# A change to a kernel

A Trainium2 kernel in Tile for eight cores. Each change is traced through the code before it is run; then its result is given, and at the end why.

## The inputs

From the reference program:

~~~python
D_MODEL = 1024
BATCH = 1
SEQ = 1024
DEPTH = 1
ATT_HEADS = 8
ATT_QK_DIM = 64
ATT_V_DIM = 2 * ATT_QK_DIM
ATT_QK_WIDTH = ATT_HEADS * 2 * ATT_QK_DIM
ATT_WIDTH = ATT_HEADS * ATT_V_DIM
Q_BLOCK = 128
REL_BUCKETS = 32
REL_MAX_DIST = 128
SSM_INNER = 2 * D_MODEL
SSM_HEAD_DIM = 64
SSM_HEADS = SSM_INNER // SSM_HEAD_DIM
SSM_GROUPS = 8
SSM_HEADS_PER_GROUP = SSM_HEADS // SSM_GROUPS
SSM_STATE = 128
SSM_CONV = 4
SSM_CHUNK = 256
SSM_CONV_DIM = SSM_INNER + 2 * SSM_GROUPS * SSM_STATE
N_BRANCH = 2
EPS = 1e-6
SPLITS = (ATT_QK_WIDTH, ATT_QK_WIDTH, ATT_WIDTH, ATT_WIDTH,
          SSM_INNER, SSM_CONV_DIM, SSM_HEADS, N_BRANCH * D_MODEL)
D_IN_PROJ = sum(SPLITS)
SPLIT_IDX = [int(v) for v in np.cumsum(SPLITS)[:-1]]
kernel_name = "hybrid_diffattn_mamba2_gated_parallel"
~~~

The reference program's inputs, by name, type and shape, before any split over the cores:

~~~text
x: bfloat16 [1, 1024, 1024]
g_pre: bfloat16 [1, 1024]
w_in: bfloat16 [1, 1024, 12320]
att_lambda_q1: bfloat16 [1, 64]
att_lambda_k1: bfloat16 [1, 64]
att_lambda_q2: bfloat16 [1, 64]
att_lambda_k2: bfloat16 [1, 64]
att_subln_g: bfloat16 [1, 128]
rel_bias: bfloat16 [32, 8]
conv_w: bfloat16 [1, 4, 4096]
conv_b: bfloat16 [1, 4096]
dt_bias: bfloat16 [1, 32]
a_log: bfloat16 [1, 32]
d_skip: bfloat16 [1, 32]
ssm_norm_g: bfloat16 [1, 2048]
w_att_proj: bfloat16 [1, 1024, 1024]
w_ssm_proj: bfloat16 [1, 2048, 1024]
w_out: bfloat16 [1, 1024, 1024]
g_post: bfloat16 [1, 1024]
~~~

## The kernel

This version passes the check below.

~~~python
import math
import ml_dtypes
import numpy as np
import concourse.bass as bass
from concourse import mybir
from concourse.kernels.custom_comms.mesh import tile_mesh_alltoall_device
from concourse.libnrt import PhysicalAddress, logical_to_physical_core_id
from concourse.replica_groups import get_dma_mask_from_physical
BF = mybir.dt.bfloat16
F32 = mybir.dt.float32
AF = mybir.ActivationFunctionType
OP = mybir.AluOpType
AX = mybir.AxisListType
GROUPS = [list(range(8))]
EPS = 1e-6
NEG = -1e30
P = 128
LAMBDA_INIT = 0.8 - 0.6 * math.exp(-0.3 * 0)
OFF_Q, OFF_K, OFF_V, OFF_G = 0, 1024, 2048, 3072
OFF_Z, OFF_XS, OFF_B, OFF_C = 4096, 6144, 8192, 9216
OFF_DT, OFF_M = 10240, 10272
def input_shard_spec():
    return {}
def _bucket(n):
    nf = np.maximum(n, 1).astype(np.float32)
    large = 16 + (np.log(nf / np.float32(16)) / np.float32(math.log(8.0)) * np.float32(16)).astype(np.int32)
    large = np.minimum(large, 31)
    return np.where(n < 16, n, large)
def _constants():
    i = np.arange(P)
    ident = np.eye(P)
    flip = np.eye(P)[::-1]
    cbm = np.where(i[None, :] >= i[:, None], 0.25, 0.0)
    neg = np.where(i[None, :] >= i[:, None], 0.0, NEG)
    ones = np.ones((P, P))
    sel = np.zeros((P, 32))
    for r in range(96):
        sel[r, r % 32] = 1.0
    packed = np.concatenate([ident, flip, cbm, neg, ones, sel], axis=1)
    tri = np.where(i[None, :] >= i[:, None], 1.0, 0.0)
    packed32 = np.concatenate([tri, np.ones((P, P))], axis=1)
    m = np.arange(384)
    dist = 255 - m
    oh = np.zeros((33, 384))
    ok = dist >= 0
    b = _bucket(np.maximum(dist, 0))
    oh[b[ok], m[ok]] = 1.0
    oh[31, ok] -= 1.0
    oh[32, ~ok] = NEG
    return (
        packed.astype(np.float32).astype(ml_dtypes.bfloat16),
        packed32.astype(np.float32),
        oh.astype(np.float32).astype(ml_dtypes.bfloat16),
    )
def _routes(arm):
    me = arm.logical % 8
    base = arm.logical - me
    res = []
    for r in range(8):
        phys = logical_to_physical_core_id(base + r, arm.node_id_4)
        res.append((PhysicalAddress.from_phys(phys), get_dma_mask_from_physical(int(arm) % 128, phys)))
    return me, res
def _gather0(tc, every, mine, pieces):
    with tc.collective(replica_groups=GROUPS, shared_outs=[every], sems=7) as cc:
        for arm in tc.SwitchCoreId([mybir.EngineType.Pool], n=128):
            me, routes = _routes(arm)
            if me:
                pa, mask = routes[0]
                for a, b in pieces:
                    cc.remote_dma_fused([bass.RemoteDMATransfer(
                        dma_engine_mask=mask,
                        src=mine[:, a:b],
                        dst=bass.Dst(every[:, me, a:b], rid=pa.rid, pnc=pa.pnc, write_sem=cc.sems[me - 1].sem),
                    )])
            else:
                cc.wait_entry_barrier(synchronizes=[every])
                for r in range(1, 8):
                    cc.wait_inc(cc.sems[r - 1], len(pieces) * bin(routes[r][1]).count("1"), acquire=[every[:, r, :]])
def kernel(tc, ins, outs):
    nc = tc.nc
    ins = {k: v[:] for k, v in ins.items()}
    pid = nc.partition_id()
    V, S, G, T = nc.vector, nc.scalar, nc.gpsimd, nc.tensor
    cbf_np, cf_np, oh_np = _constants()
    cbf_d = nc.inline_tensor(cbf_np, name="cbf")
    cf_d = nc.inline_tensor(cf_np, name="cf")
    oh_d = nc.inline_tensor(oh_np, name="oh")
    gvec_d = nc.dram_tensor("gvec", [1, 384], BF)
    x = ins["x"][0]
    w_in = ins["w_in"][0]
    out = outs[0][0]
    with (
        tc.sbuf_pool(name="cst", bufs=1) as cst,
        tc.sbuf_pool(name="wk", bufs=2) as wk,
        tc.psum_pool(name="ps", bufs=2) as ps,
        tc.psum_pool(name="ps1", bufs=1) as ps1,
        tc.psum_pool(name="ps4", bufs=4) as ps4,
    ):
        def mm(name="mm"):
            return ps.tile([P, 512], F32, name=name, tag="mm")
        def sm(shape, dt=F32, name="sm"):
            return ps1.tile(shape, dt, name=name, tag="sm")
        def tp(shape, dt=BF, name="tp"):
            return ps1.tile(shape, dt, name=name, tag="tp")
        with tc.block(schedule_with_timeline_sim=True):
            order = tc.manual_schedule(engines={mybir.EngineType.SP, mybir.EngineType.Pool})
            order.__enter__()
            SP, POOL = mybir.EngineType.SP, mybir.EngineType.Pool
            wr = w_in.rearrange("(k p) n -> p k n", p=P)
            def wslice(off, width):
                return wr[:, :, off:off + 8 * width][:, :, bass.ds(pid * width, width)]
            def crow(ap, off, width):
                return ap[:, off:off + 8 * width][:, bass.ds(pid * width, width)]
            x_sb = cst.tile([P, 8, 1024], BF, name="x_sb", tag="x16")
            gpr = cst.tile([8, P], BF, name="gpr")
            cbf = cst.tile([P, 672], BF, name="cbf")
            ident, flip = cbf[:, 0:128], cbf[:, 128:256]
            cbmask, negm = cbf[:, 256:384], cbf[:, 384:512]
            ones_bf, sel = cbf[:, 512:640], cbf[0:96, 640:672]
            cf = cst.tile([P, 256], F32, name="cf")
            tri, ones_f = cf[:, 0:128], cf[:, 128:256]
            w_big = cst.tile([P, 8, 1284], BF, name="w_big", tag="w20")
            w_q, w_k, w_vgd = w_big[:, :, 0:128], w_big[:, :, 128:256], w_big[:, :, 256:516]
            w_xbc, w_z = w_big[:, :, 516:1028], w_big[:, :, 1028:1284]
            rows = cst.tile([32, P], BF, name="rows")
            relc = cst.tile([33, 1], BF, name="relc")
            oh = cst.tile([33, 384], BF, name="oh")
            mhalf = cst.tile([P, 8], F32, name="mhalf")
            qz = cst.tile([P, 2, 1024], BF, name="qz", tag="qz4")
            lamv = cst.tile([P, 4, 64], BF, name="lamv")
            brow = cst.tile([P, 12], BF, name="brow")
            cbrow = cst.tile([P, 512], BF, name="cbrow")
            uT = cst.tile([P, 4, 1027], BF, name="uT", tag="u8")
            gsb = cst.tile([1, 384], BF, name="gsb")
            hank = cst.tile([P, 256], BF, name="hank")
            w_m = [cst.tile([P, 8, 1024], BF, name=f"w_m{j}", tag="x16" if j == 0 else "w_m1") for j in range(2)]
            w_ssm = cst.tile([P, 16, 1024], BF, name="w_ssm")
            gpost = cst.tile([P, 1024], BF, name="gpost")
            x_own = cst.tile([P, 1024], BF, name="x_own")
            xr = x.rearrange("(i p) d -> p i d", p=P)
            cw, cb_in = ins["conv_w"][0], ins["conv_b"]
            V.memset(relc[:], 1.0)
            V.memset(rows[:], 0.0)
            V.memset(qz[64:128, 0, :], 0.0)
            V.memset(qz[0:64, 1, :], 0.0)
            V.memset(cbrow[:], 0.0)
            V.memset(uT[:, :, 0:3], 0.0)
            for j in range(2):
                nc.scalar.dma_start(out=x_sb[:, j, :], in_=xr[:, j, :])
            G.memset(mhalf[:], -0.5)
            nc.gpsimd.dma_start(out=relc[0:32, :], in_=ins["rel_bias"][:, bass.ds(pid, 1)])
            nc.gpsimd.dma_start(out=rows[8:12, :], in_=crow(cw, 2048, 128))
            nc.gpsimd.dma_start(out=rows[12:16, :], in_=crow(cw, 3072, 128))
            for blk in range(2):
                nc.gpsimd.dma_start(out=rows[4 * blk:4 * blk + 4, :], in_=crow(cw, 0, 256)[:, blk * P:(blk + 1) * P])
            nc.sync.dma_start(out=ident, in_=cbf_d[:, 0:128])
            nc.sync.dma_start(out=oh[:], in_=oh_d[:])
            for j in range(2, 4):
                nc.sync.dma_start(out=x_sb[:, j, :], in_=xr[:, j, :])
            nc.sync.dma_start(out=gpr[:], in_=ins["g_pre"].rearrange("a (b c) -> (a b) c", c=P))
            nc.sync.dma_start(out=w_q, in_=wslice(OFF_Q, 128))
            nc.sync.dma_start(out=w_k, in_=wslice(OFF_K, 128))
            bank = ps1.tile([P, 512], F32, name="bank", tag="sm")
            warm = bank[:, 0:128]
            for j in range(44):
                T.matmul(warm, ident, ident, start=j == 0, stop=j == 43)
            gp_ps = tp([P, 8])
            T.transpose(gp_ps[:], gpr[:], ident[0:8, 0:8])
            gpre = cst.tile([P, 8], F32, name="gpre")
            V.tensor_copy(gpre[:], gp_ps[:])
            gps = bank[0:1, 0:384]
            T.matmul(gps, relc[:], oh[:], start=True, stop=True)
            S.copy(gsb[:], gps)
            for j in range(2):
                nc.sync.dma_start(out=x_sb[:, 4 + 2 * j:6 + 2 * j, :], in_=xr[:, 4 + 2 * j:6 + 2 * j, :])
            nc.sync.dma_start(out=gvec_d[:], in_=gsb[:])
            nc.sync.dma_start(out=w_vgd[:, :, 0:128], in_=wslice(OFF_V, 128))
            nc.sync.dma_start(out=w_vgd[:, :, 128:256], in_=wslice(OFF_G, 128))
            base = gvec_d[:]
            han_ap = bass.AP(base.tensor, base.offset, [[1, P], [1, 256]])
            nc.sync.dma_start(out=hank[:], in_=han_ap)
            nc.sync.dma_start(out=cbf[:, 128:672], in_=cbf_d[:, 128:672])
            for j, nm in enumerate(("dt_bias", "a_log", "d_skip")):
                nc.sync.dma_start(out=brow[:, 4 * j:4 * j + 4], in_=ins[nm][:, bass.ds(pid * 4, 4)].to_broadcast([P, 4]))
            nc.sync.dma_start(out=w_vgd[:, :, 256:260], in_=wslice(OFF_DT, 4))
            nc.sync.dma_start(out=w_xbc[:, :, 384:512], in_=wslice(OFF_C, 128))
            nc.sync.dma_start(out=w_xbc[:, :, 256:384], in_=wslice(OFF_B, 128))
            nc.sync.dma_start(out=w_xbc[:, :, 0:256], in_=wslice(OFF_XS, 256))
            nc.sync.dma_start(out=cbrow[0:1, 0:256], in_=crow(cb_in, 0, 256))
            nc.sync.dma_start(out=cbrow[0:1, 256:384], in_=crow(cb_in, 2048, 128))
            nc.sync.dma_start(out=cbrow[0:1, 384:512], in_=crow(cb_in, 3072, 128))
            nc.sync.dma_start(out=cf[:], in_=cf_d[:])
            nc.sync.dma_start(out=w_z, in_=wslice(OFF_Z, 256))
            nc.sync.dma_start(out=gpost[:], in_=ins["g_post"].to_broadcast([P, 1024]))
            nc.sync.dma_start(out=x_own[:], in_=x[bass.ds(pid * P, P), :])
            for j in range(2):
                nc.sync.dma_start(out=w_m[j][:], in_=wr[:, :, OFF_M + 1024 * j:OFF_M + 1024 * j + 1024])
            for j in range(2):
                nc.sync.dma_start(out=w_ssm[:, 8 * j:8 * j + 8], in_=ins["w_ssm_proj"][0].rearrange("(k p) n -> p k n", p=P)[:, 8 * j:8 * j + 8])
            xss = cst.tile([P, 8], F32, name="xss")
            xrs = cst.tile([P, 8], F32, name="xrs")
            hT = cst.tile([P, 8, 1024], BF, name="hT", tag="h16")
            kT = cst.tile([P, 1024], BF, name="kT")
            v_sb = cst.tile([P, 8, P], BF, name="v_sb")
            gs = cst.tile([P, 8, P], BF, name="gs")
            dtr = cst.tile([P, 8, 4], F32, name="dtr")
            def norm_half(h):
                tiles = [ps4.tile([P, 2, 512], BF, name="tx", tag="S") for _ in range(4)]
                for pair in range(2):
                    i0 = 4 * h + 2 * pair
                    junk = wk.tile([P, 1024], BF, name="junk", tag="p0")
                    S.activation(junk[:], x_sb[:, i0, :], AF.Square, accum_out=xss[:, i0:i0 + 1])
                    junk2 = wk.tile([P, 1024], BF, name="junk2", tag="am")
                    if h:
                        S.activation(junk2[:], x_sb[:, i0 + 1, :], AF.Square, accum_out=xss[:, i0 + 1:i0 + 2])
                    else:
                        V.tensor_tensor_reduce(junk2[:], x_sb[:, i0 + 1, :], x_sb[:, i0 + 1, :], 1.0, 0.0, OP.mult, OP.add, xss[:, i0 + 1:i0 + 2])
                    V.tensor_scalar(xrs[:, i0:i0 + 2], xss[:, i0:i0 + 2], 1.0 / 1024, EPS, OP.mult, OP.add)
                    G.tensor_tensor(xrs[:, i0:i0 + 2], xrs[:, i0:i0 + 2], mhalf[:, 0:2], OP.pow)
                    for i in (i0, i0 + 1):
                        xn = wk.tile([P, 1024], BF, name="xn", tag="p1")
                        V.tensor_scalar(xn[:], x_sb[:, i, :], xrs[:, i:i + 1], None, OP.mult)
                        c = (i % 4) * P
                        for k in range(8):
                            T.transpose(tiles[k // 2][:, k % 2, c:c + P], xn[:, k * P:(k + 1) * P], ident)
                for k in range(8):
                    dst = hT[:, k, h * 512:h * 512 + 512]
                    if k % 3 == 1:
                        S.activation(dst, tiles[k // 2][:, k % 2, :], AF.Copy, scale=gpre[:, k:k + 1])
                    else:
                        V.tensor_scalar(dst, tiles[k // 2][:, k % 2, :], gpre[:, k:k + 1], None, OP.mult)
            def qk_half(h):
                sl = slice(h * 512, h * 512 + 512)
                pq = mm()
                for k in range(8):
                    T.matmul(pq[:], w_q[:, k, :], hT[:, k, sl], start=k == 0, stop=k == 7)
                V.tensor_scalar(qz[0:64, 0, sl], pq[0:64, :], 0.125, None, OP.mult)
                S.mul(qz[64:128, 1, sl], pq[64:128, :], 0.125)
                pk = mm()
                for k in range(8):
                    T.matmul(pk[:], w_k[:, k, :], hT[:, k, sl], start=k == 0, stop=k == 7)
                S.copy(kT[:, sl], pk[:])
            def vgd(i):
                pv = mm()
                for k in range(8):
                    T.matmul(pv[:, 0:260], hT[:, k, i * P:(i + 1) * P], w_vgd[:, k, :], start=k == 0, stop=k == 7)
                S.copy(v_sb[:, i, :], pv[:, 0:128])
                th = wk.tile([P, P], BF, name="thg")
                S.activation(th[:], pv[:, 128:256], AF.Tanh, scale=0.5)
                V.scalar_tensor_tensor(gs[:, i, :], th[:], 1.0, pv[:, 128:256], OP.add, OP.mult)
                V.tensor_tensor(dtr[:, i, :], pv[:, 256:260], brow[:, 0:4], OP.add)
            hTo = cst.tile([P, 8, P], BF, name="hTo")
            oT = cst.tile([P, 8, P], BF, name="oT")
            o_all = cst.tile([P, 8, P], BF, name="o_all")
            y_all = cst.tile([P, 8, 256], BF, name="y_all")
            def attend(i):
                n = (i + 1) * P
                pr = []
                st = wk.tile([P, 16], F32, name="st")
                for c in range(2):
                    pc = wk.tile([P, 1024], BF, name=f"p{c}", tag=f"p{c}")
                    sps = []
                    for a in range(0, n, 512):
                        e = min(n, a + 512)
                        lo = max(a, n - 256)
                        sp = ps4.tile([P, 512], F32, name="sp", tag="S")
                        T.matmul(sp[:, 0:e - a], qz[:, c, i * P:(i + 1) * P], kT[:, a:e], start=True, stop=lo >= e)
                        if lo < e:
                            T.matmul(sp[:, lo - a:e - a], flip, hank[:, 256 - n + lo:256 - n + e], start=False, stop=True)
                        j = 2 * len(sps) + c
                        V.tensor_reduce(st[:, j:j + 1], sp[:, 0:e - a], AX.X, OP.max, negate=True)
                        sps.append((sp, a, e))
                    nm = st[:, c:c + 1]
                    if len(sps) == 2:
                        nm = st[:, 4 + c:5 + c]
                        V.tensor_tensor(nm, st[:, c:c + 1], st[:, 2 + c:3 + c], OP.min)
                    for j, (sp, a, e) in enumerate(sps):
                        q = 6 + 2 * j + c
                        S.activation(pc[:, a:e], sp[:, 0:e - a], AF.Exp, bias=nm, accum_out=st[:, q:q + 1])
                    pr.append(pc)
                s0, s1 = st[:, 6:7], st[:, 7:8]
                if n > 512:
                    V.tensor_tensor(st[:, 10:12], st[:, 6:8], st[:, 8:10], OP.add)
                    s0, s1 = st[:, 10:11], st[:, 11:12]
                V.reciprocal(st[:, 12:13], s1)
                V.scalar_tensor_tensor(st[:, 12:13], st[:, 12:13], s0, nlam, OP.mult, OP.mult)
                am = wk.tile([P, 1024], BF, name="am", tag="am")
                V.scalar_tensor_tensor(am[:, 0:n], pr[1][:, 0:n], st[:, 12:13], pr[0][:, 0:n], OP.mult, OP.add)
                apx = tp([P, 8, P])
                aT = wk.tile([P, 8, P], BF, name="aT")
                for kb in range(i + 1):
                    T.transpose(apx[:, kb, :], am[:, kb * P:(kb + 1) * P], ident)
                S.copy(aT[:, 0:i + 1, :], apx[:, 0:i + 1, :])
                po = bank[:, 0:128]
                for kb in range(i + 1):
                    T.matmul(po, aT[:, kb, :], v_sb[:, kb, :], start=kb == 0, stop=kb == i)
                osq = wk.tile([P, P], BF, name="osq")
                S.activation(osq[:], po, AF.Square, scale=P ** -0.5, accum_out=st[:, 13:14])
                V.scalar_tensor_tensor(st[:, 14:15], s0, EPS, s0, OP.mult, OP.mult)
                V.tensor_tensor(st[:, 14:15], st[:, 14:15], st[:, 13:14], OP.add)
                G.tensor_tensor(st[:, 15:16], st[:, 14:15], mhalf[:, 0:1], OP.pow)
                og = wk.tile([P, P], BF, name="og")
                V.scalar_tensor_tensor(og[:], po, st[:, 15:16], gs[:, i, :], OP.mult, OP.mult)
                ot = bank[:, 128:192].bitcast(BF)
                T.transpose(ot, og[:], ident)
                V.tensor_scalar(oT[:, i, :], ot, sg[:], None, OP.mult)
            bc = cst.tile([P, 2, 1024], BF, name="bc")
            BT, CT = bc[:, 0, :], bc[:, 1, :]
            btk = cst.tile([P, 8, P], BF, name="btk")
            def xbc_half(h):
                sl = slice(h * 512, h * 512 + 512)
                for blk in (3, 2, 0, 1):
                    pu = mm()
                    for k in range(8):
                        T.matmul(pu[:], w_xbc[:, k, blk * P:(blk + 1) * P], hT[:, k, sl], start=k == 0, stop=k == 7)
                    S.copy(uT[:, blk, 3 + h * 512:3 + h * 512 + 512], pu[:])
                for blk in (3, 2):
                    pc = mm()
                    for tap in range(4):
                        T.matmul(pc[:], diag[:, 4 * blk + tap, :], uT[:, blk, tap + h * 512:tap + h * 512 + 512], start=tap == 0, stop=False)
                    T.matmul(pc[:].rearrange("p (a b) -> p a b", a=4), cbrow[:, blk * P:(blk + 1) * P], ones_bf.unsqueeze(1).to_broadcast([P, 4, P]), start=False, stop=True)
                    th = wk.tile([P, 512], BF, name="thc")
                    S.activation(th[:], pc[:], AF.Tanh, scale=0.5)
                    V.scalar_tensor_tensor(bc[:, blk - 2, sl], th[:], 1.0, pc[:], OP.add, OP.mult)
                bps2 = tp([P, 4, P])
                for i in range(4):
                    T.transpose(bps2[:, i, :], BT[:, (4 * h + i) * P:(4 * h + i + 1) * P], ident)
                S.copy(btk[:, 4 * h:4 * h + 4, :], bps2[:])
            yT = cst.tile([P, 8, 2, P], BF, name="yT")
            zs = cst.tile([P, 8, 256], BF, name="zs")
            state = cst.tile([P, 4, 64], F32, name="state")
            def bc64(ap):
                return ap.unsqueeze(2).to_broadcast([P, 4, 64])
            def zproj(i):
                pz = mm()
                for k in range(8):
                    T.matmul(pz[:, 0:256], hT[:, k, i * P:(i + 1) * P], w_z[:, k, :], start=k == 0, stop=k == 7)
                th = wk.tile([P, 256], BF, name="thz")
                S.activation(th[:], pz[:, 0:256], AF.Tanh, scale=0.5)
                V.scalar_tensor_tensor(zs[:, i, :], th[:], 1.0, pz[:, 0:256], OP.add, OP.mult)
            stbs = {}
            def chunk(i):
                sb = ps4.tile([P, 512], F32, name="sb", tag="S")
                sa = ps4.tile([P, 512], F32, name="sa", tag="S")
                px, pcb, pl = sb[:, 0:256], sb[:, 256:384], sa[:]
                py, pst, off = sa[:, 0:256], sb[:, 0:256], sb[:, 256:512]
                tk = slice(i * P, i * P + P)
                T.matmul(px, ones_bf, cbrow[:, 0:256], start=True, stop=False)
                for blk in range(2):
                    for tap in range(4):
                        T.matmul(px[:, blk * P:(blk + 1) * P], uT[:, blk, tap + i * P:tap + i * P + P], diag[:, 4 * blk + tap, :], start=False, stop=blk == 1 and tap == 3)
                th = wk.tile([P, 256], BF, name="thx")
                S.activation(th[:], px, AF.Tanh, scale=0.5)
                xs = wk.tile([P, 4, 64], BF, name="xs")
                V.scalar_tensor_tensor(xs[:].rearrange("p a b -> p (a b)"), th[:], 1.0, px, OP.add, OP.mult)
                XE = wk.tile([P, 4, 64], BF, name="XE")
                G.tensor_tensor(XE[:], xs[:], bc64(xe[:, i, :]), OP.mult)
                X = wk.tile([P, 4, 64], BF, name="X")
                V.tensor_tensor(X[:], xs[:], bc64(xw[:, i, :]), OP.mult)
                T.matmul(pcb, BT[:, tk], CT[:, tk], start=True, stop=True)
                cbt = wk.tile([P, P], BF, name="cbt")
                S.mul(cbt[:], pcb, 0.25)
                T.matmul(pl.rearrange("p (a b) -> p a b", a=4), ident, negm.unsqueeze(1).to_broadcast([P, 4, P]), start=True, stop=False)
                for h in range(4):
                    j = 4 * i + h
                    T.matmul(pl[:, h * P:(h + 1) * P], sel[:, j:j + 1].to_broadcast([96, P]), rh[:], start=False, stop=h == 3)
                L = wk.tile([P, 4, P], BF, name="L")
                for h in range(4):
                    j = 4 * i + h
                    S.activation(L[:, h, :], pl[:, h * P:(h + 1) * P], AF.Exp, bias=nacs[:, j:j + 1])
                if i > 0:
                    ead = wk.tile([P, 4, P], BF, name="ead")
                    idiag(ead[:], ea[:, i, :])
                    T.matmul(off, CT[:, tk], stbs[i - 1][:].rearrange("p a b -> p (a b)"), start=True, stop=True)
                    co = wk.tile([P, 4, 64], BF, name="co")
                    S.copy(co[:].rearrange("p a b -> p (a b)"), off)
                if i < 7:
                    T.matmul(pst, btk[:, i, :], XE[:].rearrange("p a b -> p (a b)"), start=True, stop=True)
                    stf = state[:].rearrange("p a b -> p (a b)")
                    if i == 0:
                        V.tensor_copy(stf, pst)
                    else:
                        G.tensor_tensor(state[:], state[:], bc64(etot[:, i, :]), OP.mult)
                        V.tensor_tensor(stf, stf, pst, OP.add)
                    stb = stbs[i] = wk.tile([P, 4, 64], BF, name="stb")
                    S.copy(stb[:].rearrange("p a b -> p (a b)"), stf)
                M = wk.tile([P, 4, P], BF, name="M")
                V.tensor_tensor(M[:], L[:], cbt[:].unsqueeze(1).to_broadcast([P, 4, P]), OP.mult)
                for h in range(4):
                    pyh = py[:, h * 64:h * 64 + 64]
                    T.matmul(pyh, dskd[:, h, :], xs[:, h, :], start=h == 0, stop=False)
                for h in range(4):
                    pyh = py[:, h * 64:h * 64 + 64]
                    T.matmul(pyh, M[:, h, :], X[:, h, :], start=False, stop=i == 0 and h == 3)
                if i > 0:
                    for h in range(4):
                        pyh = py[:, h * 64:h * 64 + 64]
                        T.matmul(pyh, ead[:, h, :], co[:, h, :], start=False, stop=h == 3)
                y2 = wk.tile([P, 256], BF, name="y2")
                V.tensor_tensor(y2[:], py, zs[:, i, :], OP.mult)
                ys = wk.tile([P, 256], BF, name="ys")
                sy = wk.tile([P, 2], F32, name="sy")
                S.activation(ys[:], y2[:], AF.Square, scale=1.0 / 16, accum_out=sy[:, 0:1])
                V.tensor_scalar(sy[:, 0:1], sy[:, 0:1], 4 * EPS, None, OP.add)
                G.tensor_tensor(sy[:, 1:2], sy[:, 0:1], mhalf[:, 0:1], OP.pow)
                yn = wk.tile([P, 256], BF, name="yn")
                V.tensor_scalar(yn[:], y2[:], sy[:, 1:2], None, OP.mult)
                yp = bank[:, 256 + 128 * (i % 2):384 + 128 * (i % 2)].bitcast(BF).rearrange("p (a b) -> p a b", a=2)
                for blk in range(2):
                    T.transpose(yp[:, blk, :], yn[:, blk * P:(blk + 1) * P], ident)
                V.tensor_tensor(yT[:, i], yp[:], prm[:, 16:18].unsqueeze(2).to_broadcast([P, 2, P]), OP.mult)
            gate = cst.tile([P, 2048], BF, name="gate")
            def gates(nb):
                pg = mm()
                for k in range(8):
                    T.matmul(pg[:], hTo[:, k, :], w_m[nb // 2][:, k, (nb % 2) * 512:(nb % 2) * 512 + 512], start=k == 0, stop=k == 7)
                S.activation(gate[:, nb * 512:(nb + 1) * 512], pg[:], AF.Tanh, scale=0.5)
            def low(f, *a):
                with tc.high_priority(offset=-300):
                    f(*a)
            norm_half(0)
            nc.gpsimd.dma_start(out=rows[16:18, :], in_=crow(ins["ssm_norm_g"], 0, 256).rearrange("a (b c) -> (a b) c", c=P))
            nc.gpsimd.dma_start(out=rows[18:19, :], in_=ins["att_subln_g"])
            for j, nm in enumerate(("att_lambda_q1", "att_lambda_k1", "att_lambda_q2", "att_lambda_k2")):
                nc.gpsimd.dma_start(out=lamv[:, j, :], in_=ins[nm].to_broadcast([P, 64]))
            lam = cst.tile([P, 4], F32, name="lam")
            lscr = cst.tile([P, 64], F32, name="lscr")
            for j in range(2):
                V.tensor_tensor_reduce(lscr[:], lamv[:, 2 * j, :], lamv[:, 2 * j + 1, :], 1.0, 0.0, OP.mult, OP.add, lam[:, j:j + 1])
            S.activation(lam[:, 0:2], lam[:, 0:2], AF.Exp)
            V.tensor_tensor(lam[:, 2:3], lam[:, 1:2], lam[:, 0:1], OP.subtract)
            V.tensor_scalar(lam[:, 3:4], lam[:, 2:3], LAMBDA_INIT, None, OP.subtract)
            nlam = lam[:, 3:4]
            qk_half(0)
            for i in range(4): vgd(i)
            norm_half(1)
            prow_ps = tp([P, 32])
            T.transpose(prow_ps[:], rows[:], ident[0:32, 0:32])
            prm = cst.tile([P, 32], F32, name="prm")
            V.tensor_copy(prm[:], prow_ps[:])
            sg = cst.tile([P, 1], F32, name="sg")
            V.tensor_scalar(sg[:], prm[:, 18:19], 0.5 * (1.0 - LAMBDA_INIT), None, OP.mult)
            diag = cst.tile([P, 16, P], BF, name="diag")
            for j in (12, 13, 14, 15, 8, 9, 10, 11, 0, 1, 2, 3, 4, 5, 6, 7):
                G.tensor_scalar(diag[:, j, :], ident, prm[:, j:j + 1], None, OP.mult)
            order.__exit__(None, None, None)
            order = tc.manual_schedule(engines={mybir.EngineType.SP})
            order.__enter__()
            attend(0)
            attend(1)
            for i in range(4, 8): vgd(i)
            G.tensor_copy(hTo[:], hT[:, :, bass.ds(pid * P, P)])
            dt = cst.tile([P, 8, 4], F32, name="dt")
            S.activation(dt[:], dtr[:], AF.Softplus)
            aneg = cst.tile([P, 4], F32, name="aneg")
            S.activation(aneg[:], brow[:, 4:8], AF.Exp)
            adt = cst.tile([P, 8, 4], F32, name="adt")
            V.scalar_tensor_tensor(adt[:], dt[:], -1.0, aneg[:].unsqueeze(1).to_broadcast([P, 8, 4]), OP.mult, OP.mult)
            adt3 = cst.tile([P, 96], F32, name="adt3")
            adtf = adt[:].rearrange("p a b -> p (a b)")
            for r in range(3):
                V.tensor_copy(adt3[:, 32 * r:32 * r + 32], adtf)
            acp = bank[:, 192:256]
            T.matmul(bank[:, 192:224], tri, adtf, start=True, stop=True)
            T.matmul(bank[:, 224:256], ones_f, adtf, start=True, stop=True)
            acs = cst.tile([P, 64], F32, name="acs")
            V.tensor_copy(acs[:], acp)
            nacs = cst.tile([P, 32], F32, name="nacs")
            V.tensor_scalar(nacs[:], acs[:, 0:32], -1.0, None, OP.mult)
            eat = cst.tile([P, 64], F32, name="eat")
            S.activation(eat[:], acs[:], AF.Exp)
            ea = eat[:, 0:32].rearrange("p (a b) -> p a b", b=4)
            etot = eat[:, 32:64].rearrange("p (a b) -> p a b", b=4)
            dte = cst.tile([P, 32], F32, name="dte")
            V.tensor_tensor(dte[:], acs[:, 32:64], acs[:, 0:32], OP.subtract)
            S.activation(dte[:], dte[:], AF.Exp)
            xw = cst.tile([P, 8, 4], F32, name="xw")
            V.tensor_scalar(xw[:], dt[:], 0.5, None, OP.mult)
            xe = cst.tile([P, 8, 4], F32, name="xe")
            V.scalar_tensor_tensor(xe[:].rearrange("p a b -> p (a b)"), dte[:], 0.125, dt[:].rearrange("p a b -> p (a b)"), OP.mult, OP.mult)
            dsk = cst.tile([P, 4], F32, name="dsk")
            V.tensor_scalar(dsk[:], brow[:, 8:12], 0.5, None, OP.mult)
            def idiag(out_ap, ap):
                G.tensor_tensor(out_ap, ident.unsqueeze(1).to_broadcast([P, 4, P]), ap.unsqueeze(2).to_broadcast([P, 4, P]), OP.mult)
            dskd = cst.tile([P, 4, P], BF, name="dskd")
            idiag(dskd[:], dsk[:])
            rps = bank[0:96, 256:384]
            T.matmul(rps, adt3[:], tri, start=True, stop=True)
            rf = cst.tile([96, P], F32, name="rf")
            V.tensor_copy(rf[:], rps)
            rh = cst.tile([96, P], BF, name="rh")
            V.tensor_copy(rh[:], rf[:])
            V.tensor_tensor(rf[:], rf[:], rh[:], OP.subtract)
            rm = cst.tile([96, P], BF, name="rm")
            V.tensor_copy(rm[:], rf[:])
            V.tensor_tensor(rf[:], rf[:], rm[:], OP.subtract)
            V.tensor_copy(rh[32:64, :], rm[32:64, :])
            V.tensor_copy(rh[64:96, :], rf[64:96, :])
            attend(2)
            attend(3)
            xbc_half(0)
            qk_half(1)
            zproj(0)
            zproj(1)
            chunk(0)
            attend(4)
            chunk(1)
            xbc_half(1)
            attend(5)
            low(zproj, 2)
            low(zproj, 3)
            chunk(2)
            attend(6)
            for i in range(4, 8): low(zproj, i)
            chunk(3)
            attend(7)
            tile_mesh_alltoall_device(tc, o_all[:], oT[:], replica_groups=GROUPS)
            for nb in range(4): low(gates, nb)
            for i in range(4, 8): chunk(i)
            w_att = cst.tile([P, 8, 1024], BF, name="w_att", tag="w20")
            nc.sync.dma_start(out=w_att[:], in_=ins["w_att_proj"][0].rearrange("(k p) n -> p k n", p=P))
            w_out = cst.tile([P, 8, 1024], BF, name="w_out", tag="h16")
            nc.sync.dma_start(out=w_out[:], in_=ins["w_out"][0].rearrange("(k p) n -> p k n", p=P))
            tile_mesh_alltoall_device(tc, y_all[:], yT[:].rearrange("p a b c -> p a (b c)"), replica_groups=GROUPS)
            order.__exit__(None, None, None)
            mf = cst.tile([P, 2048], BF, name="mf", tag="u8")
            ma, fo = mf[:, 0:1024], mf[:, 1024:2048].rearrange("p (a b) -> p a b", a=2)
            for nb in range(2):
                sl = slice(nb * 512, nb * 512 + 512)
                pa = mm()
                for k in range(8):
                    T.matmul(pa[:], o_all[:, k, :], w_att[:, k, sl], start=k == 0, stop=k == 7)
                V.scalar_tensor_tensor(ma[:, sl], gate[:, sl], 1.0, pa[:], OP.add, OP.mult)
            mixT = cst.tile([P, 8, P], BF, name="mixT")
            for nb in range(2):
                sl = slice(nb * 512, nb * 512 + 512)
                pb = mm()
                for k in range(16):
                    T.matmul(pb[:], y_all[:, k // 2, (k % 2) * P:(k % 2) * P + P], w_ssm[:, k, sl], start=k == 0, stop=k == 15)
                mb = wk.tile([P, 512], BF, name="mb", tag="am")
                V.scalar_tensor_tensor(mb[:], gate[:, 1024 + nb * 512:1536 + nb * 512], 1.0, pb[:], OP.add, OP.mult)
                mx = wk.tile([P, 512], BF, name="mx", tag="p1")
                V.tensor_tensor(mx[:], mb[:], ma[:, sl], OP.add)
                mt = tp([P, 4, P])
                for j in range(4):
                    T.transpose(mt[:, j, :], mx[:, j * P:(j + 1) * P], ident)
                V.tensor_scalar(mixT[:, nb * 4:nb * 4 + 4, :], mt[:], 0.5, None, OP.mult)
            pfs = [ps4.tile([P, 512], F32, name="pf", tag="S") for _ in range(2)]
            fsq = wk.tile([P, 1024], BF, name="junk", tag="p0")
            u = wk.tile([P, 1024], BF, name="u", tag="p1")
            fs = cst.tile([P, 4], F32, name="fs")
            for nb in range(2):
                sl = slice(nb * 512, nb * 512 + 512)
                for k in range(8):
                    T.matmul(pfs[nb][:], mixT[:, k, :], w_out[:, k, sl], start=k == 0, stop=k == 7)
                S.activation(fsq[:, sl], pfs[nb][:], AF.Square, scale=1.0 / 32, accum_out=fs[:, nb:nb + 1])
                V.tensor_tensor(u[:, sl], pfs[nb][:], gpost[:, sl], OP.mult)
            V.tensor_scalar(fs[:, 2:3], fs[:, 0:1], fs[:, 1:2], EPS, OP.add, OP.add)
            G.tensor_tensor(fs[:, 3:4], fs[:, 2:3], mhalf[:, 0:1], OP.pow)
            fin = cst.tile([P, 1024], BF, name="fin")
            S.activation(fo[:, 1, :], u[:, 512:1024], AF.Copy, scale=fs[:, 3:4])
            V.scalar_tensor_tensor(fin[:, 0:512], u[:, 0:512], fs[:, 3:4], x_own[:, 0:512], OP.mult, OP.add)
            V.tensor_tensor(fin[:, 512:1024], fo[:, 1, :], x_own[:, 512:1024], OP.add)
        every = w_m[0]
        _gather0(tc, every[:], fin[:], [(0, 1024)])
        nc.scalar.dma_start(out=out[0:P, :], in_=fin[:])
        for r in (1, 4, 2, 5, 3, 6, 7):
            nc.sync.dma_start(out=out[r * P:(r + 1) * P, :], in_=every[:, r, :])
~~~

## The check

Each version is built for the chip and then run in the instruction-level simulator with its race detector on. The run must end, and the outputs must be finite and agree with the reference within bounds. A version can fail by a data race, a semaphore race, a deadlock, NaN or inf, wrong values, a read of memory that it has not written, or a refusal by the build. The simulator fills memory that was never written with NaN and refuses most reads of bytes that still belong to an earlier tile. Tile gives a tile its slot at its first write; tiles of one tag take their slots in the order in which the code first writes them, while other ready work may be reordered; a deadlock over slots is found when the kernel is built. The race detector takes semaphore waits and drains, with what follows from them, as order. Queue order serves between TensorE's matmuls and transposes, except in the row-tile case below; on another engine it does not order a compute instruction's write after an earlier compute instruction's read, whatever the distance. It also counts as data races, when nothing orders them, two engines on one PSUM bank and 32-partition quadrant, reads included; two matmuls from different row tiles of one tiling mode into one bank and quadrant; and two Pool instructions in which different Q7 cores both read or both write the same 16 partitions, the cores being counted from each operand's start partition. A wait on an engine's compute instruction covers its earlier compute instructions. Most reads of SBUF or PSUM bytes last written under another tensor's name are refused, padding included.

## Change 1, to the kernel above

~~~diff
--- before.py
+++ after.py
@@ -60,8 +60,8 @@
         phys = logical_to_physical_core_id(base + r, arm.node_id_4)
         res.append((PhysicalAddress.from_phys(phys), get_dma_mask_from_physical(int(arm) % 128, phys)))
     return me, res
-def _gather0(tc, every, mine, pieces):
-    with tc.collective(replica_groups=GROUPS, shared_outs=[every], sems=7) as cc:
+def _gather0(tc, whole, every, mine, pieces):
+    with tc.collective(replica_groups=GROUPS, shared_outs=[whole], sems=7) as cc:
         for arm in tc.SwitchCoreId([mybir.EngineType.Pool], n=128):
             me, routes = _routes(arm)
             if me:
@@ -70,12 +70,12 @@
                     cc.remote_dma_fused([bass.RemoteDMATransfer(
                         dma_engine_mask=mask,
                         src=mine[:, a:b],
-                        dst=bass.Dst(every[:, me, a:b], rid=pa.rid, pnc=pa.pnc, write_sem=cc.sems[me - 1].sem),
+                        dst=bass.Dst(every[me - 1][:, a:b], rid=pa.rid, pnc=pa.pnc, write_sem=cc.sems[me - 1].sem),
                     )])
             else:
-                cc.wait_entry_barrier(synchronizes=[every])
+                cc.wait_entry_barrier(synchronizes=[whole])
                 for r in range(1, 8):
-                    cc.wait_inc(cc.sems[r - 1], len(pieces) * bin(routes[r][1]).count("1"), acquire=[every[:, r, :]])
+                    cc.wait_inc(cc.sems[r - 1], len(pieces) * bin(routes[r][1]).count("1"), acquire=[every[r - 1]])
 def kernel(tc, ins, outs):
     nc = tc.nc
     ins = {k: v[:] for k, v in ins.items()}
@@ -136,7 +136,6 @@
             w_m = [cst.tile([P, 8, 1024], BF, name=f"w_m{j}", tag="x16" if j == 0 else "w_m1") for j in range(2)]
             w_ssm = cst.tile([P, 16, 1024], BF, name="w_ssm")
             gpost = cst.tile([P, 1024], BF, name="gpost")
-            x_own = cst.tile([P, 1024], BF, name="x_own")
             xr = x.rearrange("(i p) d -> p i d", p=P)
             cw, cb_in = ins["conv_w"][0], ins["conv_b"]
             V.memset(relc[:], 1.0)
@@ -192,7 +191,6 @@
             nc.sync.dma_start(out=cf[:], in_=cf_d[:])
             nc.sync.dma_start(out=w_z, in_=wslice(OFF_Z, 256))
             nc.sync.dma_start(out=gpost[:], in_=ins["g_post"].to_broadcast([P, 1024]))
-            nc.sync.dma_start(out=x_own[:], in_=x[bass.ds(pid * P, P), :])
             for j in range(2):
                 nc.sync.dma_start(out=w_m[j][:], in_=wr[:, :, OFF_M + 1024 * j:OFF_M + 1024 * j + 1024])
             for j in range(2):
@@ -448,6 +446,7 @@
             order.__enter__()
             attend(0)
             attend(1)
+            qk_half(1)
             for i in range(4, 8): vgd(i)
             G.tensor_copy(hTo[:], hT[:, :, bass.ds(pid * P, P)])
             dt = cst.tile([P, 8, 4], F32, name="dt")
@@ -499,18 +498,17 @@
             attend(2)
             attend(3)
             xbc_half(0)
-            qk_half(1)
+            attend(4)
             zproj(0)
             zproj(1)
             chunk(0)
-            attend(4)
+            attend(5)
             chunk(1)
             xbc_half(1)
-            attend(5)
+            attend(6)
             low(zproj, 2)
             low(zproj, 3)
             chunk(2)
-            attend(6)
             for i in range(4, 8): low(zproj, i)
             chunk(3)
             attend(7)
@@ -522,9 +520,11 @@
             w_out = cst.tile([P, 8, 1024], BF, name="w_out", tag="h16")
             nc.sync.dma_start(out=w_out[:], in_=ins["w_out"][0].rearrange("(k p) n -> p k n", p=P))
             tile_mesh_alltoall_device(tc, y_all[:], yT[:].rearrange("p a b c -> p a (b c)"), replica_groups=GROUPS)
+            x_all = cst.tile([P, 8, 1024], BF, name="x_all", tag="w_m1")
+            nc.sync.dma_start(out=x_all[:], in_=xr)
             order.__exit__(None, None, None)
             mf = cst.tile([P, 2048], BF, name="mf", tag="u8")
-            ma, fo = mf[:, 0:1024], mf[:, 1024:2048].rearrange("p (a b) -> p a b", a=2)
+            ma = mf[:, 0:1024]
             for nb in range(2):
                 sl = slice(nb * 512, nb * 512 + 512)
                 pa = mm()
@@ -547,22 +547,37 @@
                 V.tensor_scalar(mixT[:, nb * 4:nb * 4 + 4, :], mt[:], 0.5, None, OP.mult)
             pfs = [ps4.tile([P, 512], F32, name="pf", tag="S") for _ in range(2)]
             fsq = wk.tile([P, 1024], BF, name="junk", tag="p0")
-            u = wk.tile([P, 1024], BF, name="u", tag="p1")
-            fs = cst.tile([P, 4], F32, name="fs")
+            uf = cst.tile([P, 513], F32, name="uf", tag="u8")
+            u, ssq = uf[:].bitcast(BF), uf[:, 512:513]
+            fs = cst.tile([P, 2], F32, name="fs")
+            whole = w_m[0][:].rearrange("p a b -> p (a b)").bitcast(F32)[:, 0:7 * 513]
+            every = [whole[:, r * 513:(r + 1) * 513] for r in range(7)]
+            V.memset(whole.rearrange("p (a b) -> p a b", b=513)[:, :, 512:513], 1.0)
             for nb in range(2):
                 sl = slice(nb * 512, nb * 512 + 512)
                 for k in range(8):
                     T.matmul(pfs[nb][:], mixT[:, k, :], w_out[:, k, sl], start=k == 0, stop=k == 7)
+                V.tensor_tensor(u[:, sl], pfs[nb][:], gpost[:, sl], OP.mult)
                 S.activation(fsq[:, sl], pfs[nb][:], AF.Square, scale=1.0 / 32, accum_out=fs[:, nb:nb + 1])
-                V.tensor_tensor(u[:, sl], pfs[nb][:], gpost[:, sl], OP.mult)
-            V.tensor_scalar(fs[:, 2:3], fs[:, 0:1], fs[:, 1:2], EPS, OP.add, OP.add)
-            G.tensor_tensor(fs[:, 3:4], fs[:, 2:3], mhalf[:, 0:1], OP.pow)
-            fin = cst.tile([P, 1024], BF, name="fin")
-            S.activation(fo[:, 1, :], u[:, 512:1024], AF.Copy, scale=fs[:, 3:4])
-            V.scalar_tensor_tensor(fin[:, 0:512], u[:, 0:512], fs[:, 3:4], x_own[:, 0:512], OP.mult, OP.add)
-            V.tensor_tensor(fin[:, 512:1024], fo[:, 1, :], x_own[:, 512:1024], OP.add)
-        every = w_m[0]
-        _gather0(tc, every[:], fin[:], [(0, 1024)])
-        nc.scalar.dma_start(out=out[0:P, :], in_=fin[:])
-        for r in (1, 4, 2, 5, 3, 6, 7):
-            nc.sync.dma_start(out=out[r * P:(r + 1) * P, :], in_=every[:, r, :])
+            V.tensor_scalar(ssq, fs[:, 0:1], fs[:, 1:2], EPS, OP.add, OP.add)
+        _gather0(tc, whole, every, uf[:], [(0, 256), (256, 513)])
+        rsg = cst.tile([P, 8], F32, name="rsg")
+        plan = ((0, "S"), (1, "A"), (2, "D"), (4, "A"), (5, "A"), (6, "D"), (3, "A"), (7, "S"))
+        def scaled(r, lo, hi, how):
+            src, dst = (every[r - 1].bitcast(BF) if r else u)[:, lo:hi], x_all[:, r, lo:hi]
+            rs = rsg[:, r:r + 1]
+            if how == "D":
+                V.scalar_tensor_tensor(dst, src, rs, dst, OP.mult, OP.add)
+            else:
+                sc = wk.tile([P, 1024], BF, name="sc", tag="p0")
+                S.activation(sc[:, lo:hi], src, AF.Copy, scale=rs)
+                V.tensor_tensor(dst, dst, sc[:, lo:hi], OP.add)
+        for r, how in plan:
+            mean = (every[r - 1] if r else uf)[:, 512:513]
+            G.tensor_tensor(rsg[:, r:r + 1], mean, mhalf[:, 0:1], OP.pow)
+            if how == "S":
+                scaled(r, 0, 512, "D")
+                scaled(r, 512, 1024, "A")
+            else:
+                scaled(r, 0, 1024, how)
+            nc.sync.dma_start(out=out[r * P:(r + 1) * P, :], in_=x_all[:, r, :])
~~~

### Trace

1. Hunks, in order.
 - `_gather0` gains `whole`. `shared_outs` and `synchronizes` name it; `every` becomes a list of seven views, and destination and acquire use index `me - 1` / `r - 1`.
 - `x_own` and its load go (2 KiB of `cst`).
 - `qk_half(1)` moves ahead of `vgd(4..7)`; `attend(4)`, `attend(5)`, `attend(6)` each move earlier.
 - `x_all`, [128, 8, 1024] BF, takes tag `w_m1` and is loaded from `xr` on SP.
 - `mf` loses `fo`. `uf`, [128, 513] F32, takes tag `u8`; `u` and `ssq` are views of it. `fs` shrinks to 2 columns.
 - `whole` is an F32 view of `w_m[0]`; column 512 of each group is memset to 1.0. `fin` goes.
 - The gather sends `uf` in pieces (0,256) and (256,513). Then every core computes `rsg`, scales eight row blocks into `x_all`, and stores them.

2. Does the destination layout fit and agree? `w_m[0]` has 8·1024·2 = 16384 bytes per partition, 4096 F32 words. `whole` takes 7·513 = 3591. For me=1 the destination is `every[0]`, words 0..512; me=4 gives 1539..2051; me=7 gives 3078..3590. The receiver's acquire for r=7 is `every[6]`, the same words. Bytes start at multiples of 2052, divisible by 4, so both F32 and BF views are aligned to their element. The bitcast widens BF to F32 over a contiguous 8192-element row, an even count. Regions are disjoint.

3. Is the source complete? `u` is `uf` as BF, 1026 elements; `u[:, 0:512]` is words 0..255, `u[:, 512:1024]` words 256..511, and `ssq` is word 512. The loop writes both halves and `V.tensor_scalar(ssq, ...)` writes the last word. Piece one covers words 0..255, piece two 256..512. All 513 words are written under the name `uf` before sending.

4. Semaphore counts. Sender me posts two transfers on `cc.sems[me - 1]`; the receiver waits for `len(pieces) * bin(mask).count("1")`, that is 2 × popcount. The Trainium skill's DMA page warns that with two DMAs sharing a semaphore an intermediate value does not say which bytes landed; here the wait is for the total of both, so it cannot be met while an increment is outstanding. One sender per semaphore keeps other increments out.

5. Can a remote write reach core 0 before its own memset, or before `gates(0)` and `gates(1)` have read `w_m[0]`? The memset writes `whole[..., 512:513]`, words that remote piece two overwrites. The memset precedes the collective in code and touches the tile that `shared_outs=[whole]` names; `whole` covers words 0..3590, a superset of the memset's words. The body of the collective is not printed; its declared extent does include the memset. Gate reads are ordered before the memset, or before the collective, by the same tile's access history where they overlap. Words above 3590 get no remote write.

6. What do cores 1..7 read in `every`, where nothing arrives? `w_m[0]` was fully loaded from `w_in`, so the BF views show finite weights under their own name. The `mean` word might have been a negative or odd F32 pattern; the memset makes it 1.0, and 1.0 to the power -0.5 is 1. No NaN arises on that path. For r=0 `uf[:, 512:513]` is a mean square plus EPS, positive.

7. Slots. Tag `u8` has one slot: `uT`, then `mf`, then `uf`. `mf`'s last access is `V.tensor_tensor(mx[:], mb[:], ma[:, sl], ...)` at nb=1, before `uf`'s first write; the removed `fo` was the only later use. `uf` is 2052 bytes against the slot's 8216. Tag `w_m1`: `w_m[1]` is last read in `gates(3)`, coded well before the `x_all` load; both are 16384 bytes. That load is the last SP item under `manual_schedule`, behind the second all-to-all, so its wait for the gates holds back nothing earlier. Tag `p0`: `junk`, then `sc` seven times on two slots; each `sc` is released by the add right after it. Space shrinks overall.

8. Moved blocks: is anything used before it exists? `qk_half(1)` needs `hT` half 1 (`norm_half(1)`, earlier) and `w_q`, `w_k`. It writes columns 512:1024 of `qz` and `kT`; `attend(0)` to `attend(3)` read only columns up to 512. `attend(4)` needs `v_sb[:, 4]` and `gs[:, 4]` from `vgd(4)`, earlier in the code. `attend(6)` with n=896 needs `kT[:, 512:896]`, also written, and `sg`, `nlam` exist. `w_big` and `hT` are released to `w_att` and `w_out` only after all their readers.

9. Does the new interleaving deadlock over `ps4`, 4 slots? `attend(4)` takes four `S` tiles, each released by its own Exp; `chunk(0)` then takes `sb` and `sa`, released within the chunk. `stb` of chunk i is last read in chunk i+1 ahead of chunk i+1's own first write, on two slots. Executing in code order always finds a free slot, and the order within each tag follows that code order. No cycle.

10. `bank` is shared by `po`, `ot` and `yp`. A transpose clears `has_written` bits of the bank, so one inside a `po` accumulation would lose partial sums. Could `chunk(0)`'s `yp` transposes fall between `attend(5)`'s `po` matmuls? Both are TensorE accesses to one bank of one tensor, and those are kept in queue order as coded; the `po` loop over kb is contiguous in code. Different engines on the bank are serialized too. This closes by program order.

11. Legality of the new operations. The in-place `scalar_tensor_tensor(dst, src, rs, dst)` has two SBUF tensors and an F32 pointer scalar, all from partition 0: one quadrant, so the skill's hang condition is not met. In-place input and output coincide exactly. `activation(Copy, scale=rs)` takes a [128,1] SBUF scale, which the ScalarE page permits. Pool's pow reads SBUF only, and every operand starts at partition 0, so each core keeps its own partitions. In the tail, Square (ScalarE) and the multiply (VectorE) read the same `pfs[nb]` bank; the swap changes the order, and the bank tracking still separates them.

12. Values and outputs. The r-th block is u_r·mean^-0.5 + x rows r·128..: `x_all[:, r]` from `xr` has exactly those rows. The plan 0,1,2,4,5,6,3,7 covers all eight. In "S", columns 0:512 go through "D" and 512:1024 through "A": disjoint halves, all written before the store. `u` was BF before as well, so rounding is comparable. Each store reads `x_all[:, r, :]` after the last VectorE write to it, a tracked dependency.

13. Weighing: no fault survives. The riskiest new access is the memset of word 512 against the incoming remote piece, closed by `shared_outs=[whole]`. Remaining doubt sits on the builder accepting a widened, sliced view as a shared output. The forecast is a pass.

Verdict before the run: it passes the check (chance of passing: 83 in 100).

### Result

The version passed the check.

## Why change 1 passed

A near version produced NaN or inf:

~~~text
concourse.bass_interp.WorkerFailure: Worker process crashed during simulation: 2 (exit code 1), 3 (exit code 1), 4 (exit code 1)
Worker 2 raised bass_rust.NonfiniteError: rsg_2234 has 67 nan elements, 52.34375%
(The other workers' errors are in this exception's `raised`, and on stderr.)
~~~

From that version to this one:

~~~diff
--- before.py
+++ after.py
@@ -548,7 +548,10 @@
             pfs = [ps4.tile([P, 512], F32, name="pf", tag="S") for _ in range(2)]
             fsq = wk.tile([P, 1024], BF, name="junk", tag="p0")
-            u = cst.tile([P, 1026], BF, name="u", tag="u8")
-            ssq = u[:, 1024:1026].bitcast(F32)
+            uf = cst.tile([P, 513], F32, name="uf", tag="u8")
+            u, ssq = uf[:].bitcast(BF), uf[:, 512:513]
             fs = cst.tile([P, 2], F32, name="fs")
+            whole = w_m[0][:].rearrange("p a b -> p (a b)").bitcast(F32)[:, 0:7 * 513]
+            every = [whole[:, r * 513:(r + 1) * 513] for r in range(7)]
+            V.memset(whole.rearrange("p (a b) -> p a b", b=513)[:, :, 512:513], 1.0)
             for nb in range(2):
                 sl = slice(nb * 512, nb * 512 + 512)
@@ -558,11 +561,9 @@
                 S.activation(fsq[:, sl], pfs[nb][:], AF.Square, scale=1.0 / 32, accum_out=fs[:, nb:nb + 1])
             V.tensor_scalar(ssq, fs[:, 0:1], fs[:, 1:2], EPS, OP.add, OP.add)
-        whole = w_m[0][:].rearrange("p a b -> p (a b)")[:, 0:7 * 1026]
-        every = [whole[:, r * 1026:(r + 1) * 1026] for r in range(7)]
-        _gather0(tc, whole, every, u[:], [(0, 512), (512, 1026)])
+        _gather0(tc, whole, every, uf[:], [(0, 256), (256, 513)])
         rsg = cst.tile([P, 8], F32, name="rsg")
         plan = ((0, "S"), (1, "A"), (2, "D"), (4, "A"), (5, "A"), (6, "D"), (3, "A"), (7, "S"))
         def scaled(r, lo, hi, how):
-            src, dst = (every[r - 1] if r else u)[:, lo:hi], x_all[:, r, lo:hi]
+            src, dst = (every[r - 1].bitcast(BF) if r else u)[:, lo:hi], x_all[:, r, lo:hi]
             rs = rsg[:, r:r + 1]
             if how == "D":
@@ -573,5 +574,5 @@
                 V.tensor_tensor(dst, dst, sc[:, lo:hi], OP.add)
         for r, how in plan:
-            mean = (every[r - 1] if r else u)[:, 1024:1026].bitcast(F32)
+            mean = (every[r - 1] if r else uf)[:, 512:513]
             G.tensor_tensor(rsg[:, r:r + 1], mean, mhalf[:, 0:1], OP.pow)
             if how == "S":
~~~

The weak place is the scaling loop, which runs on every core although only core 0 receives anything. In `_gather0` a core with nonzero `me` only sends, so on cores 1 to 7 `every[r - 1]` still holds gate weights left in `w_m[0]`. Word 512 of each group then goes into `G.tensor_tensor(rsg[:, r:r + 1], mean, mhalf[:, 0:1], OP.pow)` with exponent -0.5, and a negative base gives NaN.

The protecting line is `V.memset(whole.rearrange("p (a b) -> p a b", b=513)[:, :, 512:513], 1.0)`. It sets the seven mean words per partition to 1.0, so the power is 1 on cores that receive nothing. On core 0 the piece (256, 513) overwrites them, and the acquire of `every[r - 1]` makes the later reads wait.

The near version has no such memset and reads the pair `[:, 1024:1026].bitcast(F32)` of the same leftover weights. Its message names `rsg_2234` with 67 nan elements, 52.34375%, which is 67 of 128: one [128, 1] column, about half negative, as signed weights would give. Workers 2, 3 and 4 are named and none is core 0. Which `r` failed is not printed; `r` = 1 is likely, as the first received column in the plan. The rule comes from the code and the message.

On a chip. No chip run of this version is shown, and a pass in the simulator leaves that open.

The trace in hindsight. The forecast was right, and step 6 decided it: cores 1 to 7 read leftover weights, the mean word could be negative, and the memset makes it 1.0. The near run confirms this.

Step 7 is false in "`sc` seven times on two slots": the plan has four "A" rows (1, 4, 5, 3) and two "S" rows (0, 7) with one "A" half each, so six. The conclusion stands.

Step 10 rested on a rule of the builder, that TensorE accesses to one bank of one tensor "are kept in queue order as coded". Steps 5 and 13 rested on the unprinted body of `tc.collective`. The pass settles, for the simulator, the doubt in step 13 about a widened, sliced view as shared output. Step 13 ranked the memset's order against the remote piece above the NaN risk.

To carry over. When a gather fills a buffer on one core only and every core then computes on it, check what the other cores hold there and whether an operation such as a power with exponent -0.5 stays finite on it.
